# A change to a kernel

A Trainium2 kernel in Tile for eight cores. Each change is traced through the code before it is run; then its result is given, and at the end why.

## The inputs

From the reference program:

~~~python
D_MODEL = 1024
BATCH = 1
SEQ = 2048
DEPTH = 2
CHUNK = 64
HEAD_DIM = 64
ROPE_THETA = 10000.0
EPS = 1e-6
NEG_INF = -1e30
A_Q_HEADS = 8
A_KV_HEADS = 2
A_WINDOW = 128
A_WIN_CHUNKS = A_WINDOW // CHUNK
B_HEADS = 8
B_PREV_CHUNKS = 8
B_MAX_REL = 128
C_HEADS = 8
C_V_DIM = 2 * HEAD_DIM
Q_BLOCK = 128
A_Q = A_Q_HEADS * HEAD_DIM
A_KV = A_KV_HEADS * HEAD_DIM
A_W = A_Q
B_W = B_HEADS * HEAD_DIM
EVEN_IN = A_Q + 2 * A_KV + A_W + 4 * B_W
EVEN_MIX = A_W + B_W
C_QK = C_HEADS * 2 * HEAD_DIM
C_W = C_HEADS * C_V_DIM
ODD_IN = 2 * C_QK + 2 * C_W
N_EVEN = (DEPTH + 1) // 2
N_ODD = DEPTH // 2
EVEN_SIZES = (A_Q, A_KV, A_KV, A_W, B_W, B_W, B_W, B_W)
kernel_name = "chunk_causal_hybrid_swa_relbias_diffattn"
_drawn_inputs = setup_float32
def setup_float32(seed: int = 0) -> dict:
    key = jax.random.key(0)
    ks = jax.random.split(key, 24)
    f32 = jnp.float32
    def gain(k, shape):
        return jnp.ones(shape, f32) + 0.02 * jax.random.normal(k, shape, f32)
    return {
        "x": jax.random.normal(ks[0], (BATCH, SEQ, D_MODEL), f32),
        "ev_norm": gain(ks[1], (N_EVEN, D_MODEL)),
        "ev_w_in": jax.random.normal(ks[2], (N_EVEN, D_MODEL, EVEN_IN), f32) * D_MODEL ** -0.5,
        "ev_w_out": jax.random.normal(ks[3], (N_EVEN, EVEN_MIX, D_MODEL), f32) * EVEN_MIX ** -0.5,
        "ev_a_q_norm": gain(ks[4], (N_EVEN, HEAD_DIM)),
        "ev_a_k_norm": gain(ks[5], (N_EVEN, HEAD_DIM)),
        "ev_a_sinks": jax.random.normal(ks[6], (N_EVEN, A_Q_HEADS), f32),
        "ev_b_q_norm": gain(ks[7], (N_EVEN, HEAD_DIM)),
        "ev_b_k_norm": gain(ks[8], (N_EVEN, HEAD_DIM)),
        "ev_b_rel_bias": 0.5 * jax.random.normal(ks[9], (N_EVEN, B_HEADS, 2 * B_MAX_REL + 1), f32),
        "od_norm": gain(ks[10], (N_ODD, D_MODEL)),
        "od_w_in": jax.random.normal(ks[11], (N_ODD, D_MODEL, ODD_IN), f32) * D_MODEL ** -0.5,
        "od_w_out": jax.random.normal(ks[12], (N_ODD, C_W, D_MODEL), f32) * C_W ** -0.5,
        "od_q_norm": gain(ks[13], (N_ODD, HEAD_DIM)),
        "od_k_norm": gain(ks[14], (N_ODD, HEAD_DIM)),
        "od_lambda_q1": 0.1 * jax.random.normal(ks[15], (N_ODD, HEAD_DIM), f32),
        "od_lambda_k1": 0.1 * jax.random.normal(ks[16], (N_ODD, HEAD_DIM), f32),
        "od_lambda_q2": 0.1 * jax.random.normal(ks[17], (N_ODD, HEAD_DIM), f32),
        "od_lambda_k2": 0.1 * jax.random.normal(ks[18], (N_ODD, HEAD_DIM), f32),
        "od_subln": gain(ks[19], (N_ODD, C_V_DIM)),
    }
def setup_float32(seed=0):
    import zlib
    import numpy as np
    out = dict(_drawn_inputs(seed))
    spreads = {}
    factors = {'ev_norm': 8.0,
     'ev_a_q_norm': 8.0,
     'ev_a_k_norm': 8.0,
     'ev_a_sinks': 8.0,
     'ev_b_q_norm': 8.0,
     'ev_b_k_norm': 8.0,
     'ev_b_rel_bias': 2.875,
     'od_norm': 3.695,
     'od_q_norm': 7.012,
     'od_k_norm': 7.223,
     'od_lambda_q1': 2.692,
     'od_lambda_k1': 3.707,
     'od_lambda_q2': 2.876,
     'od_lambda_k2': 5.849,
     'od_subln': 8.0}
    for name, (base, spread) in spreads.items():
        noise = np.random.default_rng([zlib.crc32(name.encode()), seed]).standard_normal(out[name].shape)
        drawn = base * np.exp(spread * noise) if base else spread * noise
        out[name] = __import__('jax').numpy.asarray(drawn.astype(out[name].dtype))
    for name, factor in factors.items():
        out[name] = (out[name] * factor).astype(out[name].dtype)
    return out
def setup_inputs():
    return {k: jnp.asarray(v).astype(jnp.bfloat16) for k, v in setup_float32(0).items()}
~~~

## The kernel

This version passes the check below.

~~~python
import math
import numpy as np
import concourse.bass as bass
import concourse.tile as tile
from concourse import mybir
from concourse.masks import make_identity
F32 = mybir.dt.float32
F16 = mybir.dt.float16
BF16 = mybir.dt.bfloat16
ACT = mybir.ActivationFunctionType
ALU = mybir.AluOpType
AX = mybir.AxisListType
S, D, P, NT = 2048, 1024, 128, 16
EPS = 1e-6
BIG = 60000.0
GROUPS = [list(range(8))]
EVEN_OFF = dict(aq=0, ak=512, av=640, ag=768, bq=1280, bk=1792, bv=2304, bg=2816)
def input_shard_spec():
    eight = ("core_a", "core_b", "hbm")
    return {
        "ev_a_sinks": (None, eight),
        "ev_b_rel_bias": (None, eight, None),
    }
def _tables():
    inv = 1.0 / (10000.0 ** (np.arange(0, 64, 2, dtype=np.float32) / np.float32(64)))
    ang = np.arange(S, dtype=np.float32)[:, None] * inv[None, :].astype(np.float32)
    cos, sin = np.cos(ang).astype(np.float32), np.sin(ang).astype(np.float32)
    tok = lambda a: np.ascontiguousarray(a.reshape(NT, P, 32).transpose(1, 0, 2))
    ch = np.arange(S) // 64
    oh16 = (ch[None, :] % 16 == np.arange(16)[:, None]).astype(np.float32)
    oh32 = (ch[None, :] == np.arange(32)[:, None]).astype(np.float32)
    qa = np.zeros((16, S), np.float32)
    qb = np.zeros((32, S), np.float32)
    for t in range(NT):
        for cq in (2 * t, 2 * t + 1):
            cols = slice(cq * 64, cq * 64 + 64)
            okA = {(cq - j) % 16 for j in range(3)}
            okB = {(cq - j) % 16 for j in range(9)}
            for j in range(16):
                qa[j, cols] = 0.0 if j in okA else -BIG
                qb[j, cols] = 0.0 if j in okB else -BIG
            for c in range(2 * t - 8, 2 * t - 2):
                qb[16 + c % 16, cols] = 1.0
    qc = np.where(np.arange(32)[:, None] <= ch[None, :], 0.0, -BIG).astype(np.float32)
    auxA = np.stack([qa, oh16 * BIG], 1)
    auxB = np.stack([qb, np.concatenate([oh16 * BIG, oh16], 0)], 1)
    auxC = np.stack([qc, oh32 * BIG], 1)
    return tok(cos), tok(sin), auxA.astype(np.float16), auxB.astype(np.float16), auxC.astype(np.float16)
def kernel(tc, ins, outs):
    nc = tc.nc
    out = outs[0]
    cos_np, sin_np, auxA_np, auxB_np, auxC_np = _tables()
    cos_d = nc.inline_tensor(cos_np, name="cos_tab")
    sin_d = nc.inline_tensor(sin_np, name="sin_tab")
    auxA_d = nc.inline_tensor(auxA_np, name="aux_a")
    auxB_d = nc.inline_tensor(auxB_np, name="aux_b")
    auxC_d = nc.inline_tensor(auxC_np, name="aux_c")
    lam_init = 0.8 - 0.6 * math.exp(-0.3)
    V, A, G, PE = nc.vector, nc.scalar, nc.gpsimd, nc.tensor
    pid = nc.partition_id()
    from contextlib import ExitStack
    with ExitStack() as es:
        es.enter_context(nc.allow_non_contiguous_dma(reason="small gathers"))
        es.enter_context(nc.allow_low_precision(reason="fp16 operands"))
        cst = es.enter_context(tc.tile_pool(name="cst", bufs=1))
        wk = es.enter_context(tc.tile_pool(name="wk", bufs=3))
        sm = es.enter_context(tc.tile_pool(name="sm", bufs=6))
        l1s = ExitStack()
        l1p = l1s.enter_context(tc.tile_pool(name="l1p", bufs=1))
        xo = cst.tile([P, 2, D], BF16, name="xo")
        g1 = cst.tile([P, D], BF16, name="g1", tag="gd")
        nc.sync.dma_start(out=xo[:, 0, :], in_=ins["x"][0, bass.ds(pid * 128, 128), :])
        A.dma_start(out=g1[:], in_=ins["ev_norm"][0].partition_broadcast(P))
        nc.sync.dma_start(out=xo[:, 1, :], in_=ins["x"][0, bass.ds(pid * 128 + 1024, 128), :])
        w1 = cst.tile([P, 8, 512], BF16, name="w1")
        w1v = ins["ev_w_in"][0].rearrange("(k p) n -> p k n", p=P)
        kvh = (pid // 4) * 64
        hq = pid * 64
        secs = [("aq", hq), ("bq", hq), ("ak", kvh), ("bk", hq), ("av", kvh), ("bv", hq), ("ag", hq), ("bg", hq)]
        for j, (nm, off) in enumerate(secs):
            nc.sync.dma_start(out=w1[:, :, j * 64:(j + 1) * 64], in_=w1v[:, :, bass.ds(off + EVEN_OFF[nm], 64)])
        idb = cst.tile([P, P], BF16, name="idb")
        make_identity(nc, idb[:])
        idh = cst.tile([P, P], F16, name="idh")
        V.tensor_copy(idh[:], idb[:])
        mhalf = cst.tile([P, 64], F32, name="mhalf")
        V.memset(mhalf[:], -0.5)
        hT = [cst.tile([P, 1024], F16, name=f"hT{h}") for h in range(2)]
        yT = [cst.tile([P, 8, 128], F16, name=f"yT{h}") for h in range(2)]
        x2 = cst.tile([P, 2, D], F32, name="x2")
        def rms_scale(dst, ssq, inv_n, eps, n):
            t = sm.tile([P, n], F32, name="rms_t", tag=f"rms{n}")
            V.tensor_scalar(t[:], ssq, inv_n, eps, ALU.mult, ALU.add)
            G.tensor_tensor(dst, t[:], mhalf[:, 0:n], ALU.pow)
        def a2a(src, dst):
            with tc.collective(replica_groups=GROUPS, shared_outs=[dst[:]], sems=1) as cc:
                (recv,) = cc.sems
                inc = cc.remote_dma_broadcast_einops(dst[:], src[:], remote_sem=recv, rearrange="R p S c -> S p R c")
                cc.wait_inc(recv, inc, acquire=[dst[:]])
        def gather(src, dst):
            with tc.collective(replica_groups=GROUPS, shared_outs=[dst[:]], sems=1) as cc:
                (recv,) = cc.sems
                inc = cc.remote_dma_broadcast_einops(dst[:], src[:], remote_sem=recv, repeat="R p f -> S p R f")
                cc.wait_inc(recv, inc, acquire=[dst[:]])
        ps_ = es.enter_context(tc.tile_pool(name="ps1", bufs=1, space=bass.MemoryType.PSUM))
        class PS:
            def tile(self, shape, dt, name=None, tag=None):
                tag = tag or name
                return ps_.tile(shape, dt, name=name, tag=tag, bufs={"pj": 2, "S": 2}.get(tag, 1))
        ps = PS()
        def norm_gather(src, gain, h, dst):
            h16 = wk.tile([P, D], F16, name="h16", bufs=1)
            ss = sm.tile([P, 1], F32, name="ss2")
            A.activation(h16[:], src, ACT.Square, accum_out=ss[:])
            rs = sm.tile([P, 1], F32, name="rs2")
            rms_scale(rs[:], ss[:], 1.0 / D, EPS, 1)
            V.scalar_tensor_tensor(h16[:], src, rs[:], gain[:], ALU.mult, ALU.mult)
            th = ps.tile([P, 8, P], F16, name="thp", tag="pt")
            for k in range(8):
                PE.transpose(th[:, k, :], h16[:, k * P:(k + 1) * P], idh[:])
            A.copy(hT[h][:], th[:].rearrange("p k c -> p (k c)"))
            gather(hT[h], dst)
        hA1 = [cst.tile([P, 8, 1024], F16, name=f"hB{h}", tag=f"xh{h}") for h in range(2)]
        for h in range(2):
            norm_gather(xo[:, h, :], g1, h, hA1[h])
        def bload(ap1d, n, name):
            t = cst.tile([P, n], BF16, name=name)
            A.dma_start(out=t[:], in_=ap1d.partition_broadcast(P))
            return t
        gaq = bload(ins["ev_a_q_norm"][0], 64, "gaq")
        gak = bload(ins["ev_a_k_norm"][0], 64, "gak")
        gbq = bload(ins["ev_b_q_norm"][0], 64, "gbq")
        gbk = bload(ins["ev_b_k_norm"][0], 64, "gbk")
        gq2 = bload(ins["od_q_norm"][0], 64, "gq2")
        gk2 = bload(ins["od_k_norm"][0], 64, "gk2")
        cosT = cst.tile([P, NT, 32], F32, name="cosT", tag="yr0")
        sinT = cst.tile([P, NT, 32], F32, name="sinT", tag="yr1")
        nc.sync.dma_start(out=cosT[:], in_=cos_d[:])
        nc.sync.dma_start(out=sinT[:], in_=sin_d[:])
        QKa = l1p.tile([P, 2, S], F16, name="QKa")
        QKb = l1p.tile([P, 2, S], F16, name="QKb")
        Q1 = cst.tile([P, 2, S], F16, name="Q1")
        Q2 = cst.tile([P, 2, S], F16, name="Q2")
        G.memset(QKa[64:128], 0.0)
        G.memset(QKb[0:64], 0.0)
        nc.sync.dma_start(out=QKa[64:80], in_=auxA_d[:])
        nc.sync.dma_start(out=QKb[0:32], in_=auxB_d[:])
        rel = ins["ev_b_rel_bias"]
        T = nc.dram_tensor("rel_ext", [1, 384], BF16)
        r1 = rel[0, 0:1, :]
        nc.sync.dma_start(out=T[0:1, 0:256], in_=r1[:, 1:257])
        nc.sync.dma_start(out=T[0, 256:383].unsqueeze(1), in_=r1[0, 256:257].partition_broadcast(127))
        biasn = l1p.tile([P, 256], BF16, name="biasn")
        hk = wk.tile([P, 256], BF16, name="hk", tag="th")
        nc.sync.dma_start(out=hk[:], in_=bass.AP(T[:].tensor, 0, [[1, P], [1, 256]]))
        V.tensor_copy(biasn[:], hk[:, ::-1])
        cfb = cst.tile([P, 1], BF16, name="cfb")
        V.memset(cfb[:], 1.0)
        nc.sync.dma_start(out=cfb[16:32], in_=r1[0, 256:257].partition_broadcast(16))
        V.tensor_scalar(QKb[0:32, 0, :], QKb[0:32, 0, :], cfb[0:32], None, ALU.mult)
        sinkb = cst.tile([P, 1], BF16, name="sinkb")
        nc.sync.dma_start(out=sinkb[:], in_=ins["ev_a_sinks"][0].partition_broadcast(P))
        sink = cst.tile([P, 1], F32, name="sink")
        V.tensor_copy(sink[:], sinkb[:])
        nsk = cst.tile([P, 2], F32, name="nsk")
        V.memset(nsk[:], 3.0e38)
        V.tensor_scalar(nsk[:, 0:1], sinkb[:], -1.0, None, ALU.mult)
        def rope_tables(gq, gk, nm, pool):
            g = cst.tile([P, 2, 64], F32, name="gt" + nm)
            gn = cst.tile([P, 2, 64], F32, name="gn" + nm)
            V.tensor_scalar(g[:, 0, :], gq[:], 0.125, None, ALU.mult)
            V.tensor_copy(g[:, 1, :], gk[:])
            V.tensor_scalar(gn[:, :, 0:32], g[:, :, 32:64], -1.0, None, ALU.mult)
            V.tensor_copy(gn[:, :, 32:64], g[:, :, 0:32])
            c = pool.tile([P, NT, 2, 64], F32, name="C" + nm)
            s = pool.tile([P, NT, 2, 64], F32, name="Sn" + nm)
            for j in range(2):
                for tab, gg, dst in ((cosT, g, c), (sinT, gn, s)):
                    V.tensor_tensor(
                        dst[:, :, j, :].rearrange("p t (h d) -> p t h d", h=2),
                        tab[:].unsqueeze(2).to_broadcast([P, NT, 2, 32]),
                        gg[:, j, :].rearrange("p (h d) -> p h d", h=2).unsqueeze(1).to_broadcast([P, NT, 2, 32]),
                        ALU.mult)
            return c, s
        C1, S1 = rope_tables(gaq, gak, "1", l1p)
        gb = cst.tile([P, 2, 64], F32, name="gb")
        V.tensor_scalar(gb[:, 0, :], gbq[:], 0.125, None, ALU.mult)
        V.tensor_copy(gb[:, 1, :], gbk[:])
        w2 = cst.tile([P, 8, 512], BF16, name="w2")
        w2v = ins["od_w_in"][0].rearrange("(k p) n -> p k n", p=P)
        for j in range(4):
            nc.sync.dma_start(out=w2[:, :, j * 128:(j + 1) * 128], in_=w2v[:, :, bass.ds(pid * 128 + j * 1024, 128)])
        wo1 = cst.tile([P, 8, D], BF16, name="wo1", tag="wo")
        nc.sync.dma_start(out=wo1[0:64], in_=ins["ev_w_out"][0, 0:512, :].rearrange("(r p) n -> p r n", p=64))
        nc.sync.dma_start(out=wo1[64:128], in_=ins["ev_w_out"][0, 512:1024, :].rearrange("(r p) n -> p r n", p=64))
        g2 = cst.tile([P, D], BF16, name="g2", tag="gd")
        nc.sync.dma_start(out=g2[:], in_=ins["od_norm"][0].partition_broadcast(P))
        sub = bload(ins["od_subln"][0], 128, "sub")
        nc.sync.dma_start(out=Q1[64:96], in_=auxC_d[:])
        nc.sync.dma_start(out=Q2[0:32], in_=auxC_d[:])
        G.memset(Q1[96:128], 0.0)
        G.memset(Q2[32:64], 0.0)
        subs = cst.tile([P, 128], F32, name="subs")
        V.tensor_scalar(subs[:], sub[:], 0.5 * (1.0 - lam_init), None, ALU.mult)
        lqs = [bload(ins["od_lambda_" + n][0], 64, "l" + n) for n in ("q1", "k1", "q2", "k2")]
        lsum = cst.tile([P, 2], F32, name="lsum")
        ltmp = cst.tile([P, 64], F32, name="ltmp")
        for j in range(2):
            V.tensor_tensor(ltmp[:], lqs[2 * j][:], lqs[2 * j + 1][:], ALU.mult)
            V.tensor_reduce(lsum[:, j:j + 1], ltmp[:], AX.X, ALU.add)
        lexp = cst.tile([P, 2], F32, name="lexp")
        A.activation(lexp[:], lsum[:], ACT.Exp)
        nlam = cst.tile([P, 1], F32, name="nlam")
        V.tensor_tensor(nlam[:], lexp[:, 1:2], lexp[:, 0:1], ALU.subtract)
        V.tensor_scalar(nlam[:], nlam[:], -lam_init, None, ALU.add)
        yr = [cst.tile([P, 8, 128], F16, name=f"yr{h}", tag=f"yr{h}") for h in range(2)]
        V1 = l1p.tile([P, NT, 128], F16, name="V1")
        V2 = cst.tile([P, NT, 128], F16, name="V2")
        SG = cst.tile([P, NT, 128], F16, name="SG")
        hA = [cst.tile([P, 8, 1024], F16, name=f"hA{h}", tag=f"xh{h}") for h in range(2)]
        def qk_norm(pj, eps):
            sq = wk.tile([P, 256], F32, name="sq", bufs=2)
            A.activation(sq[:], pj[:, 0:256], ACT.Square)
            ss = sm.tile([P, 4], F32, name="ss")
            V.tensor_reduce(ss[:], sq[:].rearrange("p (g d) -> p g d", g=4), AX.X, ALU.add)
            rs = sm.tile([P, 4], F32, name="rs")
            rms_scale(rs[:], ss[:], 1.0 / 64, eps, 4)
            qn = wk.tile([P, 4, 64], F32, name="qn", bufs=2)
            V.tensor_tensor(qn[:], pj[:, 0:256].rearrange("p (g d) -> p g d", g=4),
                            rs[:].unsqueeze(2).to_broadcast([P, 4, 64]), ALU.mult)
            return qn
        def put_qk(ps, qk16, dlo, dhi, t):
            tq = ps.tile([P, 2, P], F16, name="tq", tag="x")
            for j in range(2):
                PE.transpose(tq[:, j, :], qk16[:, j * 128:(j + 1) * 128], idh[:])
            c = slice(t * P, (t + 1) * P)
            V.tensor_copy(dlo[0:64, :, c], tq[0:64])
            A.copy(dhi[64:128, :, c], tq[64:128])
        st = {}
        def proj1(t):
            pj = ps.tile([P, 512], F32, name="pj")
            for k in range(8):
                PE.matmul(pj[:], hA1[t // 8][:, t % 8, k * P:(k + 1) * P], w1[:, k, :], start=(k == 0), stop=(k == 7))
            qn = qk_norm(pj, EPS)
            A.activation(V1[:, t, :], pj[:, 256:384], ACT.Copy, scale=0.5)
            th = wk.tile([P, 128], F32, name="th")
            A.activation(th[:], pj[:, 384:512], ACT.Tanh, scale=0.5)
            sg = wk.tile([P, 128], F32, name="sg", bufs=4)
            V.scalar_tensor_tensor(sg[:], th[:], 1.0, pj[:, 384:512], ALU.add, ALU.mult)
            qk16 = wk.tile([P, 2, 2, 64], F16, name="qk16")
            q4 = qn[:].rearrange("p (a b) d -> p a b d", a=2)
            G.tensor_tensor(qk16[:, :, 1, :], q4[:, :, 1, :], gb[:], ALU.mult)
            t1 = wk.tile([P, 2, 64], F32, name="t1")
            t2 = wk.tile([P, 2, 64], F32, name="t2")
            G.tensor_tensor(t1[:], q4[:, :, 0, :], C1[:, t], ALU.mult)
            for h in range(2):
                G.tensor_tensor(t2[:, :, h * 32:h * 32 + 32], q4[:, :, 0, 32 - h * 32:64 - h * 32],
                                S1[:, t, :, h * 32:h * 32 + 32], ALU.mult)
            G.tensor_tensor(qk16[:, :, 0, :], t1[:], t2[:], ALU.add)
            st[t] = dict(sg=sg, qk=qk16)
        def turn1(t):
            put_qk(ps, st[t]["qk"][:].rearrange("p a b d -> p (a b d)"), QKa, QKb, t)
        def geom1(t):
            n0 = max(0, t - 1)
            nn = (t + 1 - n0) * P
            f0 = max(0, t - 4)
            nf = max(0, (t - 1 - f0)) * P
            return n0, nn, f0, nf, 256 - nn, 512 - nn, 512 + nf
        def score1(t):
            Sx = ps.tile([P, 1024], F32, name="Sx", tag="S")
            n0, nn, f0, nf, a0, b0, b1 = geom1(t)
            q = slice(t * P, (t + 1) * P)
            PE.matmul(Sx[:, a0:256], QKa[:, 0, q], QKa[:, 1, n0 * P:(t + 1) * P], start=True, stop=True)
            PE.matmul(Sx[:, b0:512], QKb[:, 0, q], QKb[:, 1, n0 * P:(t + 1) * P], start=True, stop=False)
            PE.matmul(Sx[:, b0:512], idb[:], biasn[:, 256 - nn:256], start=False, stop=True)
            if nf:
                PE.matmul(Sx[:, 512:b1], QKb[:, 0, q], QKb[:, 1, f0 * P:f0 * P + nf], start=True, stop=True)
            nm = sm.tile([P, 2], F32, name="nm")
            V.tensor_reduce(nm[:, 0:1], Sx[:, a0:256], AX.X, ALU.max, negate=True)
            V.tensor_reduce(nm[:, 1:2], Sx[:, b0:b1], AX.X, ALU.max, negate=True)
            V.tensor_tensor(nm[:], nm[:], nsk[:], ALU.min)
            p = wk.tile([P, 1024], F16, name="p1")
            l = sm.tile([P, 2], F32, name="l")
            es = sm.tile([P, 1], F32, name="es")
            A.activation(p[:, a0:256], Sx[:, a0:256], ACT.Exp, bias=nm[:, 0:1], accum_out=l[:, 0:1])
            A.activation(p[:, b0:b1], Sx[:, b0:b1], ACT.Exp, bias=nm[:, 1:2], accum_out=l[:, 1:2])
            A.activation(es[:], sink[:], ACT.Exp, bias=nm[:, 0:1])
            V.tensor_tensor(l[:, 0:1], l[:, 0:1], es[:], ALU.add)
            r = sm.tile([P, 2], F32, name="r")
            V.reciprocal(r[:], l[:])
            st[t].update(p=p, r=r)
        def mix1(t):
            n0, nn, f0, nf, a0, b0, b1 = geom1(t)
            p = st[t]["p"]
            cols = [a0 + i * P for i in range(nn // P)] + [b0 + i * P for i in range(nn // P)] + [512 + i * P for i in range(nf // P)]
            kts = [n0 + i for i in range(nn // P)] * 2 + [f0 + i for i in range(nf // P)]
            na = nn // P
            pt = ps.tile([P, 8, P], F16, name="pt")
            for i, c in enumerate(cols):
                PE.transpose(pt[:, i, :], p[:, c:c + P], idh[:])
            pts = wk.tile([P, 8, P], F16, name="pts")
            n = len(cols)
            A.copy(pts[:, 0:n, :], pt[:, 0:n, :])
            o = ps.tile([P, 128], F32, name="o", tag="x")
            for i in range(n):
                lo = 0 if i < na else 64
                PE.matmul(o[:, lo:lo + 64], pts[:, i, :], V1[:, kts[i], lo:lo + 64],
                          start=(i == 0 or i == na), stop=(i == na - 1 or i == n - 1))
            y = wk.tile([P, 128], F16, name="y1")
            r, sg = st[t]["r"], st[t]["sg"]
            for j in range(2):
                c = slice(j * 64, j * 64 + 64)
                V.scalar_tensor_tensor(y[:, c], o[:, c], r[:, j:j + 1], sg[:, c], ALU.mult, ALU.mult)
            st[t]["y"] = y
        def tail1(t):
            y = st.pop(t)["y"]
            ty = ps.tile([P, P], F16, name="ty", tag="x")
            PE.transpose(ty[:], y[:], idh[:])
            V.tensor_copy(yT[t // 8][:, t % 8, :], ty[:])
        def out1(h):
            for n in range(2):
                po = ps.tile([P, 512], F32, name="po", tag="pj")
                for k in range(8):
                    PE.matmul(po[:], yr[h][:, k, :], wo1[:, k, n * 512:(n + 1) * 512], start=(k == 0), stop=(k == 7))
                V.tensor_tensor(x2[:, h, n * 512:(n + 1) * 512], po[:], xo[:, h, n * 512:(n + 1) * 512], ALU.add)
            norm_gather(x2[:, h, :], g2, h, hA[h])
        rt2 = []
        def proj2(t):
            C2, S2 = rt2
            h, R = t // 8, t % 8
            pj = ps.tile([P, 512], F32, name="pj")
            for k in range(8):
                PE.matmul(pj[:], hA[h][:, R, k * P:(k + 1) * P], w2[:, k, :], start=(k == 0), stop=(k == 7))
            qn = qk_norm(pj, EPS)
            A.copy(V2[:, t, :], pj[:, 256:384])
            th = wk.tile([P, 128], F32, name="th")
            A.activation(th[:], pj[:, 384:512], ACT.Tanh, scale=0.5)
            sg = wk.tile([P, 128], F32, name="sg", bufs=4)
            V.scalar_tensor_tensor(sg[:], th[:], 1.0, pj[:, 384:512], ALU.add, ALU.mult)
            G.tensor_tensor(SG[:, t, :], sg[:], subs[:], ALU.mult)
            q4 = qn[:].rearrange("p (a b) d -> p a b d", a=2)
            t1 = wk.tile([P, 2, 2, 64], F32, name="u1", tag="t1")
            t2 = wk.tile([P, 2, 2, 64], F32, name="u2", tag="t2")
            bc = lambda a, n: a.unsqueeze(2).to_broadcast([P, 2, 2, n])
            V.tensor_tensor(t1[:], q4, bc(C2[:, t], 64), ALU.mult)
            for hh in range(2):
                G.tensor_tensor(t2[:, :, :, hh * 32:hh * 32 + 32], q4[:, :, :, 32 - hh * 32:64 - hh * 32],
                                bc(S2[:, t, :, hh * 32:hh * 32 + 32], 32), ALU.mult)
            qk16 = wk.tile([P, 256], F16, name="qk16b", tag="qk16")
            G.tensor_tensor(qk16[:], t1[:].rearrange("p a b d -> p (a b d)"), t2[:].rearrange("p a b d -> p (a b d)"), ALU.add)
            st[t] = dict(qk=qk16)
        def turn2(t):
            put_qk(ps, st.pop(t)["qk"][:], Q1, Q2, t)
        def run(stages, lo, hi):
            span = max(d for _, d in stages)
            for step in range(lo, hi + span):
                for f, d in stages:
                    if lo <= step - d < hi:
                        f(step - d)
        def turn_score1(t):
            turn1(t)
            score1(t)
        def mark1(t):
            tail1(t)
            if t % 8 == 7:
                a2a(yT[t // 8], yr[t // 8])
            if t == 3:
                rt2.extend(rope_tables(gq2, gk2, "2", cst))
            if t == 10:
                out1(0)
        run([(proj1, 0), (turn_score1, 1), (mark1, 3), (mix1, 2)], 0, NT)
        l1s.close()
        wo2 = cst.tile([P, 8, D], BF16, name="wo2", tag="wo")
        nc.sync.dma_start(out=wo2[:], in_=ins["od_w_out"][0].rearrange("(r p) n -> p r n", p=P))
        l2p = es.enter_context(tc.tile_pool(name="l2p", bufs=1, reuse_waits="tile"))
        wc = es.enter_context(tc.tile_pool(name="wc", bufs=2, reuse_waits="tile"))
        yT2 = [l2p.tile([P, 8, 128], F16, name=f"zT{h}") for h in range(2)]
        yr2 = [l2p.tile([P, 8, 128], F16, name=f"zr{h}") for h in range(2)]
        fin = [l2p.tile([P, D], BF16, name=f"fin{h}") for h in range(2)]
        s2 = {}
        def score2(i):
            n = i + 1
            chunks = [(c, min(n, c + 8)) for c in range(0, n, 8)]
            nch = len(chunks)
            q = slice(i * P, (i + 1) * P)
            pm = [wc.tile([P, S], F16, name=f"pm{m}") for m in range(2)]
            nm = sm.tile([P, 2, 2], F32, name="nm2")
            l = sm.tile([P, 2, 2], F32, name="l2")
            for ci, (k0, k1) in enumerate(chunks):
                for m, Q in enumerate((Q1, Q2)):
                    w = (k1 - k0) * P
                    Sx = ps.tile([P, 1024], F32, name="Sx", tag="S")
                    for c0 in range(0, w, 512):
                        c1 = min(w, c0 + 512)
                        PE.matmul(Sx[:, c0:c1], Q[:, 0, q], Q[:, 1, k0 * P + c0:k0 * P + c1], start=True, stop=True)
                    V.tensor_reduce(nm[:, m, ci:ci + 1], Sx[:, 0:w], AX.X, ALU.max, negate=True)
                    A.activation(pm[m][:, k0 * P:k1 * P], Sx[:, 0:w], ACT.Exp, bias=nm[:, m, ci:ci + 1],
                                 accum_out=l[:, m, ci:ci + 1])
            r = sm.tile([P, 2], F32, name="r2")
            if nch == 1:
                lt = l[:, :, 0]
            else:
                mn = sm.tile([P, 2], F32, name="mn")
                V.tensor_tensor(mn[:], nm[:, :, 0], nm[:, :, 1], ALU.min)
                df = sm.tile([P, 2, 2], F32, name="df")
                V.tensor_tensor(df[:], mn[:].unsqueeze(2).to_broadcast([P, 2, 2]), nm[:], ALU.subtract)
                al = sm.tile([P, 2, 2], F32, name="al")
                A.activation(al[:], df[:], ACT.Exp)
                la = sm.tile([P, 2, 2], F32, name="la")
                V.tensor_tensor(la[:], l[:], al[:], ALU.mult)
                ltt = sm.tile([P, 2], F32, name="ltt")
                V.tensor_tensor(ltt[:], la[:, :, 0], la[:, :, 1], ALU.add)
                lt = ltt[:]
            V.reciprocal(r[:], lt)
            be = sm.tile([P, 1], F32, name="be")
            V.scalar_tensor_tensor(be[:], lt[:, 0:1], nlam[:], r[:, 1:2], ALU.mult, ALU.mult)
            dg = []
            for ci in range(nch):
                d2 = wc.tile([P, P], F16, name=f"d2{ci}")
                if nch == 1:
                    d1 = idh
                    G.tensor_scalar(d2[:], idh[:], be[:], None, ALU.mult)
                else:
                    d1 = wc.tile([P, P], F16, name=f"d1{ci}")
                    G.tensor_scalar(d1[:], idh[:], al[:, 0, ci:ci + 1], None, ALU.mult)
                    G.tensor_scalar(d2[:], idh[:], al[:, 1, ci:ci + 1], be[:], ALU.mult, ALU.mult)
                dg.append((d1, d2))
            s2[i] = dict(pm=pm, dg=dg, r=r)
        def mix2(i):
            n = i + 1
            pm, dg = s2[i]["pm"], s2[i]["dg"]
            o = ps.tile([P, 128], F32, name="o", tag=("x", "pt")[i % 2])
            for g0 in range(0, n, 4):
                g1_ = min(n, g0 + 4)
                at = ps.tile([P, 4, P], F32, name="at", tag="pj")
                for k in range(g0, g1_):
                    d1, d2 = dg[k // 8]
                    PE.matmul(at[:, k - g0, :], pm[0][:, k * P:(k + 1) * P], d1[:], start=True, stop=False)
                    PE.matmul(at[:, k - g0, :], pm[1][:, k * P:(k + 1) * P], d2[:], start=False, stop=True)
                ats = wc.tile([P, 4, P], F16, name="ats", bufs=3)
                eng = A.copy if (g0 // 4) % 2 == 0 else V.tensor_copy
                eng(ats[:, 0:g1_ - g0], at[:, 0:g1_ - g0])
                for k in range(g0, g1_):
                    PE.matmul(o[:], ats[:, k - g0, :], V2[:, k, :], start=(k == 0), stop=(k == n - 1))
            s2[i]["o"] = o
        def tail2(i):
            d = s2.pop(i)
            o, r = d["o"], d["r"]
            jk = wc.tile([P, 128], F32, name="jk")
            ss = sm.tile([P, 1], F32, name="sso")
            A.activation(jk[:], o[:], ACT.Square, scale=r[:, 0:1], accum_out=ss[:])
            rs = sm.tile([P, 1], F32, name="rso")
            rms_scale(rs[:], ss[:], 1.0 / 128, EPS, 1)
            f = sm.tile([P, 1], F32, name="f")
            V.tensor_tensor(f[:], rs[:], r[:, 0:1], ALU.mult)
            y = wc.tile([P, 128], F16, name="y2")
            V.scalar_tensor_tensor(y[:], o[:], f[:], SG[:, i, :], ALU.mult, ALU.mult)
            ty = ps.tile([P, P], F16, name="ty2", tag=("x", "pt")[i % 2])
            PE.transpose(ty[:], y[:], idh[:])
            V.tensor_copy(yT2[i // 8][:, i % 8, :], ty[:])
        def out2(h):
            po = ps.tile([P, 1024], F32, name="po2", tag="S")
            for n in range(2):
                for k in range(8):
                    PE.matmul(po[:, n * 512:(n + 1) * 512], yr2[h][:, k, :], wo2[:, k, n * 512:(n + 1) * 512],
                              start=(k == 0), stop=(k == 7))
                V.tensor_tensor(fin[h][:, n * 512:(n + 1) * 512], po[:, n * 512:(n + 1) * 512],
                                x2[:, h, n * 512:(n + 1) * 512], ALU.add)
        def finish(h):
            out2(h)
            fa = cst.tile([P, 8, D], BF16, name=f"fa{h}", tag=f"xh{h}")
            gather(fin[h], fa)
            ov = out[0, h * 1024:(h + 1) * 1024, :].rearrange("(r p) d -> p r d", p=P)
            nc.sync.dma_start(out=ov, in_=fa[:])
        def attend2(order, after):
            for k in range(len(order) + 2):
                if k < len(order):
                    score2(order[k])
                if 1 <= k <= len(order):
                    mix2(order[k - 1])
                if k >= 2:
                    tail2(order[k - 2])
                if k in after:
                    after[k]()
        run([(proj2, 0), (turn2, 1)], 0, 4)
        out1(1)
        run([(proj2, 0), (turn2, 1)], 4, 8)
        attend2(list(range(8)), {})
        a2a(yT2[0], yr2[0])
        run([(proj2, 0), (turn2, 1)], 8, 16)
        attend2(list(range(15, 7, -1)), {3: lambda: finish(0)})
        a2a(yT2[1], yr2[1])
        finish(1)
~~~

## The check

Each version is built for the chip and then run in the instruction-level simulator with its race detector on. The run must end, and the outputs must be finite and agree with the reference within bounds. A version can fail by a data race, a semaphore race, a deadlock, NaN or inf, wrong values, a read of memory that it has not written, or a refusal by the build. The simulator fills memory that was never written with NaN and refuses most reads of bytes that still belong to an earlier tile. Tile gives a tile its slot at its first write; tiles of one tag take their slots in the order in which the code first writes them, while other ready work may be reordered; a deadlock over slots is found when the kernel is built.

## Change 1, to the kernel above

~~~diff
--- before.py
+++ after.py
@@ -108,13 +108,17 @@
                 tag = tag or name
                 return ps_.tile(shape, dt, name=name, tag=tag, bufs={"pj": 2, "S": 2}.get(tag, 1))
         ps = PS()
-        def norm_gather(src, gain, h, dst):
+        hn = {}
+        def norm(src, gain, h):
             h16 = wk.tile([P, D], F16, name="h16", bufs=1)
             ss = sm.tile([P, 1], F32, name="ss2")
             A.activation(h16[:], src, ACT.Square, accum_out=ss[:])
             rs = sm.tile([P, 1], F32, name="rs2")
             rms_scale(rs[:], ss[:], 1.0 / D, EPS, 1)
             V.scalar_tensor_tensor(h16[:], src, rs[:], gain[:], ALU.mult, ALU.mult)
+            hn[h] = h16
+        def spread(h, dst):
+            h16 = hn[h]
             th = ps.tile([P, 8, P], F16, name="thp", tag="pt")
             for k in range(8):
                 PE.transpose(th[:, k, :], h16[:, k * P:(k + 1) * P], idh[:])
@@ -122,7 +126,8 @@
             gather(hT[h], dst)
         hA1 = [cst.tile([P, 8, 1024], F16, name=f"hB{h}", tag=f"xh{h}") for h in range(2)]
         for h in range(2):
-            norm_gather(xo[:, h, :], g1, h, hA1[h])
+            norm(xo[:, h, :], g1, h)
+            spread(h, hA1[h])
         def bload(ap1d, n, name):
             t = cst.tile([P, n], BF16, name=name)
             A.dma_start(out=t[:], in_=ap1d.partition_broadcast(P))
@@ -141,8 +146,8 @@
         QKb = l1p.tile([P, 2, S], F16, name="QKb")
         Q1 = cst.tile([P, 2, S], F16, name="Q1")
         Q2 = cst.tile([P, 2, S], F16, name="Q2")
-        G.memset(QKa[64:128], 0.0)
-        G.memset(QKb[0:64], 0.0)
+        V.memset(QKa[64:128], 0.0)
+        V.memset(QKb[0:64], 0.0)
         nc.sync.dma_start(out=QKa[64:80], in_=auxA_d[:])
         nc.sync.dma_start(out=QKb[0:32], in_=auxB_d[:])
         rel = ins["ev_b_rel_bias"]
@@ -151,7 +156,7 @@
         nc.sync.dma_start(out=T[0:1, 0:256], in_=r1[:, 1:257])
         nc.sync.dma_start(out=T[0, 256:383].unsqueeze(1), in_=r1[0, 256:257].partition_broadcast(127))
         biasn = l1p.tile([P, 256], BF16, name="biasn")
-        hk = wk.tile([P, 256], BF16, name="hk", tag="th")
+        hk = wk.tile([P, 256], BF16, name="hk", tag="th", bufs=2)
         nc.sync.dma_start(out=hk[:], in_=bass.AP(T[:].tensor, 0, [[1, P], [1, 256]]))
         V.tensor_copy(biasn[:], hk[:, ::-1])
         cfb = cst.tile([P, 1], BF16, name="cfb")
@@ -198,8 +203,8 @@
         sub = bload(ins["od_subln"][0], 128, "sub")
         nc.sync.dma_start(out=Q1[64:96], in_=auxC_d[:])
         nc.sync.dma_start(out=Q2[0:32], in_=auxC_d[:])
-        G.memset(Q1[96:128], 0.0)
-        G.memset(Q2[32:64], 0.0)
+        V.memset(Q1[96:128], 0.0)
+        V.memset(Q2[32:64], 0.0)
         subs = cst.tile([P, 128], F32, name="subs")
         V.tensor_scalar(subs[:], sub[:], 0.5 * (1.0 - lam_init), None, ALU.mult)
         lqs = [bload(ins["od_lambda_" + n][0], 64, "l" + n) for n in ("q1", "k1", "q2", "k2")]
@@ -237,29 +242,61 @@
             V.tensor_copy(dlo[0:64, :, c], tq[0:64])
             A.copy(dhi[64:128, :, c], tq[64:128])
         st = {}
-        def proj1(t):
-            pj = ps.tile([P, 512], F32, name="pj")
-            for k in range(8):
+        rt2 = []
+        def live(t):
+            return 0 <= t < NT
+        def project1(t, ks):
+            if not live(t):
+                return
+            if ks[0] == 0:
+                st[t] = dict(pj=ps.tile([P, 512], F32, name="pj"))
+            pj = st[t]["pj"]
+            for k in ks:
                 PE.matmul(pj[:], hA1[t // 8][:, t % 8, k * P:(k + 1) * P], w1[:, k, :], start=(k == 0), stop=(k == 7))
-            qn = qk_norm(pj, EPS)
-            A.activation(V1[:, t, :], pj[:, 256:384], ACT.Copy, scale=0.5)
-            th = wk.tile([P, 128], F32, name="th")
-            A.activation(th[:], pj[:, 384:512], ACT.Tanh, scale=0.5)
-            sg = wk.tile([P, 128], F32, name="sg", bufs=4)
-            V.scalar_tensor_tensor(sg[:], th[:], 1.0, pj[:, 384:512], ALU.add, ALU.mult)
+        def squares1(t):
+            if not live(t):
+                return
+            d = st[t]
+            d["sq"] = wk.tile([P, 256], F32, name="sq", bufs=2)
+            A.activation(d["sq"][:], d["pj"][:, 0:256], ACT.Square)
+        def gates1(t):
+            if not live(t):
+                return
+            d = st[t]
+            A.activation(V1[:, t, :], d["pj"][:, 256:384], ACT.Copy, scale=0.5)
+            d["th"] = wk.tile([P, 128], F32, name="th", bufs=2)
+            A.activation(d["th"][:], d["pj"][:, 384:512], ACT.Tanh, scale=0.5)
+            ss = sm.tile([P, 4], F32, name="ss")
+            V.tensor_reduce(ss[:], d["sq"][:].rearrange("p (g d) -> p g d", g=4), AX.X, ALU.add)
+            d["rs"] = sm.tile([P, 4], F32, name="rs")
+            rms_scale(d["rs"][:], ss[:], 1.0 / 64, EPS, 4)
+        def swish1(t):
+            if not live(t):
+                return
+            d = st[t]
+            d["sg"] = wk.tile([P, 128], F32, name="sg", bufs=6)
+            V.scalar_tensor_tensor(d["sg"][:], d["th"][:], 1.0, d["pj"][:, 384:512], ALU.add, ALU.mult)
+        def rotate1(t):
+            if not live(t):
+                return
+            d = st[t]
+            qn = wk.tile([P, 4, 64], F32, name="qn", bufs=2)
+            V.tensor_tensor(qn[:], d["pj"][:, 0:256].rearrange("p (g d) -> p g d", g=4),
+                            d["rs"][:].unsqueeze(2).to_broadcast([P, 4, 64]), ALU.mult)
             qk16 = wk.tile([P, 2, 2, 64], F16, name="qk16")
             q4 = qn[:].rearrange("p (a b) d -> p a b d", a=2)
             G.tensor_tensor(qk16[:, :, 1, :], q4[:, :, 1, :], gb[:], ALU.mult)
-            t1 = wk.tile([P, 2, 64], F32, name="t1")
-            t2 = wk.tile([P, 2, 64], F32, name="t2")
+            t1 = wk.tile([P, 2, 64], F32, name="t1", bufs=2)
+            t2 = wk.tile([P, 2, 64], F32, name="t2", bufs=2)
             G.tensor_tensor(t1[:], q4[:, :, 0, :], C1[:, t], ALU.mult)
             for h in range(2):
                 G.tensor_tensor(t2[:, :, h * 32:h * 32 + 32], q4[:, :, 0, 32 - h * 32:64 - h * 32],
                                 S1[:, t, :, h * 32:h * 32 + 32], ALU.mult)
             G.tensor_tensor(qk16[:, :, 0, :], t1[:], t2[:], ALU.add)
-            st[t] = dict(sg=sg, qk=qk16)
+            d["qk"] = qk16
         def turn1(t):
-            put_qk(ps, st[t]["qk"][:].rearrange("p a b d -> p (a b d)"), QKa, QKb, t)
+            if live(t):
+                put_qk(ps, st[t]["qk"][:].rearrange("p a b d -> p (a b d)"), QKa, QKb, t)
         def geom1(t):
             n0 = max(0, t - 1)
             nn = (t + 1 - n0) * P
@@ -267,64 +304,94 @@
             nf = max(0, (t - 1 - f0)) * P
             return n0, nn, f0, nf, 256 - nn, 512 - nn, 512 + nf
         def score1(t):
+            if not live(t):
+                return
+            n0, nn, f0, nf, a0, b0, b1 = geom1(t)
             Sx = ps.tile([P, 1024], F32, name="Sx", tag="S")
-            n0, nn, f0, nf, a0, b0, b1 = geom1(t)
             q = slice(t * P, (t + 1) * P)
             PE.matmul(Sx[:, a0:256], QKa[:, 0, q], QKa[:, 1, n0 * P:(t + 1) * P], start=True, stop=True)
             PE.matmul(Sx[:, b0:512], QKb[:, 0, q], QKb[:, 1, n0 * P:(t + 1) * P], start=True, stop=False)
             PE.matmul(Sx[:, b0:512], idb[:], biasn[:, 256 - nn:256], start=False, stop=True)
             if nf:
                 PE.matmul(Sx[:, 512:b1], QKb[:, 0, q], QKb[:, 1, f0 * P:f0 * P + nf], start=True, stop=True)
+            st[t]["S"] = Sx
+        def peaks1(t):
+            if not live(t):
+                return
+            n0, nn, f0, nf, a0, b0, b1 = geom1(t)
+            Sx = st[t]["S"]
             nm = sm.tile([P, 2], F32, name="nm")
             V.tensor_reduce(nm[:, 0:1], Sx[:, a0:256], AX.X, ALU.max, negate=True)
             V.tensor_reduce(nm[:, 1:2], Sx[:, b0:b1], AX.X, ALU.max, negate=True)
             V.tensor_tensor(nm[:], nm[:], nsk[:], ALU.min)
-            p = wk.tile([P, 1024], F16, name="p1")
-            l = sm.tile([P, 2], F32, name="l")
-            es = sm.tile([P, 1], F32, name="es")
+            st[t]["nm"] = nm
+        def exps1(t):
+            if not live(t):
+                return
+            n0, nn, f0, nf, a0, b0, b1 = geom1(t)
+            d = st[t]
+            Sx, nm = d["S"], d["nm"]
+            d["p"] = p = wk.tile([P, 1024], F16, name="p1", bufs=2)
+            d["l"] = l = sm.tile([P, 2], F32, name="l")
+            d["es"] = es = sm.tile([P, 1], F32, name="es")
             A.activation(p[:, a0:256], Sx[:, a0:256], ACT.Exp, bias=nm[:, 0:1], accum_out=l[:, 0:1])
             A.activation(p[:, b0:b1], Sx[:, b0:b1], ACT.Exp, bias=nm[:, 1:2], accum_out=l[:, 1:2])
             A.activation(es[:], sink[:], ACT.Exp, bias=nm[:, 0:1])
-            V.tensor_tensor(l[:, 0:1], l[:, 0:1], es[:], ALU.add)
-            r = sm.tile([P, 2], F32, name="r")
-            V.reciprocal(r[:], l[:])
-            st[t].update(p=p, r=r)
+        def sums1(t):
+            if not live(t):
+                return
+            d = st[t]
+            V.tensor_tensor(d["l"][:, 0:1], d["l"][:, 0:1], d["es"][:], ALU.add)
+            d["r"] = sm.tile([P, 2], F32, name="r")
+            V.reciprocal(d["r"][:], d["l"][:])
+        def flip1(t):
+            if not live(t):
+                return
+            n0, nn, f0, nf, a0, b0, b1 = geom1(t)
+            d = st[t]
+            cols = [a0 + i * P for i in range(nn // P)] + [b0 + i * P for i in range(nn // P)] + [512 + i * P for i in range(nf // P)]
+            d["pt"] = ps.tile([P, 8, P], F16, name="pt")
+            for i, c in enumerate(cols):
+                PE.transpose(d["pt"][:, i, :], d["p"][:, c:c + P], idh[:])
+        def land1(t):
+            if not live(t):
+                return
+            n0, nn, f0, nf, a0, b0, b1 = geom1(t)
+            n = 2 * (nn // P) + nf // P
+            d = st[t]
+            d["pts"] = wk.tile([P, 8, P], F16, name="pts", bufs=2)
+            A.copy(d["pts"][:, 0:n, :], d["pt"][:, 0:n, :])
         def mix1(t):
+            if not live(t):
+                return
             n0, nn, f0, nf, a0, b0, b1 = geom1(t)
-            p = st[t]["p"]
-            cols = [a0 + i * P for i in range(nn // P)] + [b0 + i * P for i in range(nn // P)] + [512 + i * P for i in range(nf // P)]
+            d = st[t]
             kts = [n0 + i for i in range(nn // P)] * 2 + [f0 + i for i in range(nf // P)]
-            na = nn // P
-            pt = ps.tile([P, 8, P], F16, name="pt")
-            for i, c in enumerate(cols):
-                PE.transpose(pt[:, i, :], p[:, c:c + P], idh[:])
-            pts = wk.tile([P, 8, P], F16, name="pts")
-            n = len(cols)
-            A.copy(pts[:, 0:n, :], pt[:, 0:n, :])
+            na, n = nn // P, len(kts)
             o = ps.tile([P, 128], F32, name="o", tag="x")
             for i in range(n):
                 lo = 0 if i < na else 64
-                PE.matmul(o[:, lo:lo + 64], pts[:, i, :], V1[:, kts[i], lo:lo + 64],
+                PE.matmul(o[:, lo:lo + 64], d["pts"][:, i, :], V1[:, kts[i], lo:lo + 64],
                           start=(i == 0 or i == na), stop=(i == na - 1 or i == n - 1))
-            y = wk.tile([P, 128], F16, name="y1")
-            r, sg = st[t]["r"], st[t]["sg"]
+            d["y"] = y = wk.tile([P, 128], F16, name="y1")
             for j in range(2):
                 c = slice(j * 64, j * 64 + 64)
-                V.scalar_tensor_tensor(y[:, c], o[:, c], r[:, j:j + 1], sg[:, c], ALU.mult, ALU.mult)
-            st[t]["y"] = y
+                V.scalar_tensor_tensor(y[:, c], o[:, c], d["r"][:, j:j + 1], d["sg"][:, c], ALU.mult, ALU.mult)
         def tail1(t):
+            if not live(t):
+                return
             y = st.pop(t)["y"]
             ty = ps.tile([P, P], F16, name="ty", tag="x")
             PE.transpose(ty[:], y[:], idh[:])
             V.tensor_copy(yT[t // 8][:, t % 8, :], ty[:])
         def out1(h):
+            po = ps.tile([P, 1024], F32, name="po", tag="S")
             for n in range(2):
-                po = ps.tile([P, 512], F32, name="po", tag="pj")
+                c = slice(n * 512, (n + 1) * 512)
                 for k in range(8):
-                    PE.matmul(po[:], yr[h][:, k, :], wo1[:, k, n * 512:(n + 1) * 512], start=(k == 0), stop=(k == 7))
-                V.tensor_tensor(x2[:, h, n * 512:(n + 1) * 512], po[:], xo[:, h, n * 512:(n + 1) * 512], ALU.add)
-            norm_gather(x2[:, h, :], g2, h, hA[h])
-        rt2 = []
+                    PE.matmul(po[:, c], yr[h][:, k, :], wo1[:, k, c], start=(k == 0), stop=(k == 7))
+                V.tensor_tensor(x2[:, h, c], po[:, c], xo[:, h, c], ALU.add)
+            norm(x2[:, h, :], g2, h)
         def proj2(t):
             C2, S2 = rt2
             h, R = t // 8, t % 8
@@ -333,14 +400,14 @@
                 PE.matmul(pj[:], hA[h][:, R, k * P:(k + 1) * P], w2[:, k, :], start=(k == 0), stop=(k == 7))
             qn = qk_norm(pj, EPS)
             A.copy(V2[:, t, :], pj[:, 256:384])
-            th = wk.tile([P, 128], F32, name="th")
+            th = wk.tile([P, 128], F32, name="th", bufs=2)
             A.activation(th[:], pj[:, 384:512], ACT.Tanh, scale=0.5)
-            sg = wk.tile([P, 128], F32, name="sg", bufs=4)
+            sg = wk.tile([P, 128], F32, name="sg", bufs=6)
             V.scalar_tensor_tensor(sg[:], th[:], 1.0, pj[:, 384:512], ALU.add, ALU.mult)
             G.tensor_tensor(SG[:, t, :], sg[:], subs[:], ALU.mult)
             q4 = qn[:].rearrange("p (a b) d -> p a b d", a=2)
-            t1 = wk.tile([P, 2, 2, 64], F32, name="u1", tag="t1")
-            t2 = wk.tile([P, 2, 2, 64], F32, name="u2", tag="t2")
+            t1 = wk.tile([P, 2, 2, 64], F32, name="u1", tag="t1", bufs=2)
+            t2 = wk.tile([P, 2, 2, 64], F32, name="u2", tag="t2", bufs=2)
             bc = lambda a, n: a.unsqueeze(2).to_broadcast([P, 2, 2, n])
             V.tensor_tensor(t1[:], q4, bc(C2[:, t], 64), ALU.mult)
             for hh in range(2):
@@ -357,18 +424,34 @@
                 for f, d in stages:
                     if lo <= step - d < hi:
                         f(step - d)
-        def turn_score1(t):
-            turn1(t)
-            score1(t)
-        def mark1(t):
-            tail1(t)
-            if t % 8 == 7:
-                a2a(yT[t // 8], yr[t // 8])
-            if t == 3:
-                rt2.extend(rope_tables(gq2, gk2, "2", cst))
-            if t == 10:
+        def step1(s):
+            gates1(s - 1)
+            tail1(s - 6)
+            project1(s, (0, 1))
+            swish1(s - 1)
+            land1(s - 5)
+            turn1(s - 2)
+            project1(s, (2, 3, 4))
+            score1(s - 3)
+            exps1(s - 4)
+            rotate1(s - 1)
+            mix1(s - 5)
+            peaks1(s - 3)
+            sums1(s - 4)
+            if s == 16:
                 out1(0)
-        run([(proj1, 0), (turn_score1, 1), (mark1, 3), (mix1, 2)], 0, NT)
+            if s == 17:
+                spread(0, hA[0])
+            project1(s, (5, 6, 7))
+            squares1(s)
+            flip1(s - 4)
+            if s == 13:
+                a2a(yT[0], yr[0])
+        with tc.manual_schedule(engines={mybir.EngineType.PE, mybir.EngineType.Activation, mybir.EngineType.DVE, mybir.EngineType.Pool}):
+            for s_ in range(NT + 6):
+                step1(s_)
+        rt2.extend(rope_tables(gq2, gk2, "2", cst))
+        a2a(yT[1], yr[1])
         l1s.close()
         wo2 = cst.tile([P, 8, D], BF16, name="wo2", tag="wo")
         nc.sync.dma_start(out=wo2[:], in_=ins["od_w_out"][0].rearrange("(r p) n -> p r n", p=P))
@@ -484,6 +567,7 @@
                     after[k]()
         run([(proj2, 0), (turn2, 1)], 0, 4)
         out1(1)
+        spread(1, hA[1])
         run([(proj2, 0), (turn2, 1)], 4, 8)
         attend2(list(range(8)), {})
         a2a(yT2[0], yr2[0])
~~~

### Trace

1. The diff, hunk by hunk.
 - `norm_gather` splits into `norm` (fills `h16`, stored in `hn[h]`) and `spread` (transposes into `thp`, tag `pt`, then `hT[h]` and the gather).
 - Four memsets on `QKa`, `QKb`, `Q1`, `Q2` move from Pool to DVE.
 - `hk` and `th` share tag `th` with `bufs=2`; `t1`/`t2` also 2, `p1` and `pts` 2, `sg` 6.
 - Layer 1 is cut into `project1`, `squares1`, `gates1`, `swish1`, `rotate1`, `turn1`, `score1`, `peaks1`, `exps1`, `sums1`, `flip1`, `land1`, `mix1`, `tail1`.
 - `out1` uses one two-bank `po` of tag `S` and only calls `norm`.
 - `step1(s)` runs 22 times inside `tc.manual_schedule` over PE, Activation, DVE and Pool; `a2a(yT[0], yr[0])` at s=13, `out1(0)` at 16, `spread(0, hA[0])` at 17.
 - `rt2.extend(rope_tables(gq2, gk2, "2", cst))` and `a2a(yT[1], yr[1])` move behind the loop; `spread(1, hA[1])` follows `out1(1)`.

2. Memsets. The DMAs `QKa[64:80]`, `QKb[0:32]` still follow the memsets of the same tiles, and the Q1/Q2 memsets cover 96:128 and 32:64, beside the DMA rows 64:96 and 0:32. DVE may write fp16 in SBUF. Every row is written before `score1` reads it. Closed.

3. `norm` and `spread`. Is `h16`, `bufs=1`, overwritten before its transposes? Startup order is norm(0), spread(0), norm(1), spread(1); later norm(0) at s=16, spread(0) at s=17, then norm(1), spread(1). The next writer always comes after the previous reader. Closed.

4. Order of data in the steps, tile t.
 - `project1` and `squares1` at step t; `gates1`, `swish1`, `rotate1` at t+1; `turn1` at t+2; `score1` and `peaks1` at t+3; `exps1`, `sums1`, `flip1` at t+4; `land1`, `mix1` at t+5; `tail1` at t+6.
 - First trips: s=0 only projects tile 0; s=1 reads `d["sq"]` made at the end of s=0; s=2 turns the `qk` of `rotate1(0)` from s=1; s=3 scores tile 0.
 - Middle, s=10: score1(7), exps1(6), mix1(5), tail1(4).
 - Last, s=21: tail1(15) alone.
 - Each dictionary entry exists before use, and `st.pop` comes at t+6. Closed.

5. PSUM space: `pj` 2 banks, `S` 2×2, `pt` 1, `x` 1: 8 of 8, unchanged.
 - `pj(s)` is first written in step s; `pj(s-2)` was last read by `rotate1` in step s-1. Two slots suffice.
 - Tag `x` goes ty, tq, o within a step, each evacuated by lines written before the next.
 - `pt(s-5)` is copied by `land1` before `flip1(s-4)`; at s=17 `thp` lies between land1(12) and flip1(13).
 - Does the projection group, left open over other matmuls, lose its bits? It has its own bank, and the Trainium skill's PSUM page confines `first_mm` clearing to the output's bank and quadrants. Closed.

6. Tag `S` at s=16. S(13) was written by score1(13) and is read by exps1(13) only at s=17. `po` takes the slot freed by exps1(12), earlier in step 16. At s=17 score1(14) comes before exps1(13); a slot is free because the DVE adds of `out1(0)` have released `po`, and slots come from a free pool. Closed.

7. SBUF rotation. `sg` lives from step t+1 to t+5, five at once against six slots. `p1` is written and transposed in one step. `qk16` spans two steps against three slots; `pts` and `th` one step; `y1` one boundary. The smaller counts save more than `sg` adds, so space does not grow.

8. What does `a2a(yT[0], yr[0])` at s=13 write? The source is ready: tail1(7) ran at the start of step 13. The destination is `yr[0]`, declared `tag=f"yr{h}"`, in `cst` with `bufs=1`. The same tag holds `cosT = cst.tile([P, NT, 32], F32, name="cosT", tag="yr0")`. So `yr[0]` gets its slot only once every accessor of `cosT` has run.

9. Who reads `cosT`? `rope_tables` reads it for table "1" before the loop and for table "2" through `V.tensor_tensor(dst..., tab[:]...)`. Before the change the second call stood at `t == 3`, ahead of the a2a at t=7. Now it stands after all 22 steps. Hence the write of `yr[0]` at s=13 waits for DVE instructions written after step 21.

10. Can the loop reach its end without that write? At s=16 `out1(0)` has `PE.matmul(po[:, c], yr[h][:, k, :], ...)`, which needs the a2a. The DVE adds into `x2` need these matmuls, and every later DVE line of the block follows them in manual order. If DVE keeps the written order, the ring is: rope "2" on DVE, after the x2 add on DVE, after the PE matmul, after the a2a, after the release of `cosT`, after rope "2".

11. Could rope "2" be moved ahead of the block, since `gq2`, `gk2` and the two tables are ready early? An ordinary scheduler could fill idle DVE time with it. The block names DVE among its manually ordered engines, which points to written order there. Whether later instructions may enter the block is not shown. `sinT` and `yr[1]` do not suffer: the second a2a is written after the rope.

12. Remaining places. `hA[0]` reuses `xh0`, last read by project1(7) at s=7, before the gather at s=17. `hA[1]` is gathered after step 15 reads `hA1[1]`. `fin`, `fa` and layer 2 are untouched.

13. Weighing: data order, banks and rotation hold. One place where written order contradicts slot order is tag `yr0`: a new tile is written at s=13 while the old one still has a reader behind the loop. With DVE pinned, this should appear as a slot deadlock at build time; only hoisting rope "2" out of its place would escape it, and then `yr[0]` would be the riskiest access of a passing version.

Verdict before the run: it deadlocks (chance of passing: 22 in 100).

### Result

The version passed the check.

## Why change 1 passed

A near version was refused by the build:

~~~text
AssertionError: In a pool, same tags must have the same bufs, align_bytes and offset, but bufs 2 != 3 or align_bytes 32 != 32 or offset None != None for th
~~~

From that version to this one (the hunks that bear on the fault; 7 others are left out):

~~~diff
--- before.py
+++ after.py
@@ -152,5 +157,5 @@
         nc.sync.dma_start(out=T[0, 256:383].unsqueeze(1), in_=r1[0, 256:257].partition_broadcast(127))
         biasn = l1p.tile([P, 256], BF16, name="biasn")
-        hk = wk.tile([P, 256], BF16, name="hk", tag="th")
+        hk = wk.tile([P, 256], BF16, name="hk", tag="th", bufs=2)
         nc.sync.dma_start(out=hk[:], in_=bass.AP(T[:].tensor, 0, [[1, P], [1, 256]]))
         V.tensor_copy(biasn[:], hk[:, ::-1])
@@ -395,12 +401,12 @@
             qn = qk_norm(pj, EPS)
             A.copy(V2[:, t, :], pj[:, 256:384])
-            th = wk.tile([P, 128], F32, name="th")
+            th = wk.tile([P, 128], F32, name="th", bufs=2)
             A.activation(th[:], pj[:, 384:512], ACT.Tanh, scale=0.5)
-            sg = wk.tile([P, 128], F32, name="sg", bufs=4)
+            sg = wk.tile([P, 128], F32, name="sg", bufs=6)
             V.scalar_tensor_tensor(sg[:], th[:], 1.0, pj[:, 384:512], ALU.add, ALU.mult)
             G.tensor_tensor(SG[:, t, :], sg[:], subs[:], ALU.mult)
             q4 = qn[:].rearrange("p (a b) d -> p a b d", a=2)
-            t1 = wk.tile([P, 2, 2, 64], F32, name="u1", tag="t1")
-            t2 = wk.tile([P, 2, 2, 64], F32, name="u2", tag="t2")
+            t1 = wk.tile([P, 2, 2, 64], F32, name="u1", tag="t1", bufs=2)
+            t2 = wk.tile([P, 2, 2, 64], F32, name="u2", tag="t2", bufs=2)
             bc = lambda a, n: a.unsqueeze(2).to_broadcast([P, 2, 2, n])
             V.tensor_tensor(t1[:], q4, bc(C2[:, t], 64), ALU.mult)
~~~

The rule comes from the message: every tile of one tag in a pool must ask for the same `bufs`. The change lowers `d["th"] = wk.tile([P, 128], F32, name="th", bufs=2)`, while `wk` defaults to 3. Tag `th` is also asked for by `hk` and by `proj2`.

The near version left `hk = wk.tile([P, 256], BF16, name="hk", tag="th")` and the `th` of `proj2` at the default, and the build stopped with "bufs 2 != 3" for `th`. The pair is likely `hk` and the `th` of `gates1`, since `proj2` is called later. Now all three say `bufs=2`, and `proj2` likewise agrees on `sg` (6) and on `t1` and `t2` (2), which would have clashed next (not run). In the kernel before the change, all requests for `th` took the default.

The other weak place is tag `yr0`: `yr[0]` is written by the transfer at s=13, before the code of table "2" that reads `cosT`. The second `rope_tables` needs only `cosT`, `sinT`, `gq2`, `gk2` and fresh `gt2`, `gn2`, `C2`, `Sn2` slots, nothing from the loop. The pass shows that no slot cycle arose; likely these reads were placed early.

On a chip. No chip run of this version is shown, and a pass in the simulator leaves that open.

The trace in hindsight. Steps 10 and 13 went wrong. Step 11 asked whether table "2" could run ahead of the block and left that open, and step 13 still forecast a deadlock from the ring of step 10. The ring in step 10 needs the edge "rope "2" on DVE, after the x2 add on DVE", yet `rt2.extend(rope_tables(gq2, gk2, "2", cst))` is printed outside `with tc.manual_schedule(...)`, and its operands are all ready before the loop. Ready work may be reordered, so an order inside the block did not establish that edge. The wait on the transfer supplies none either: it holds no engine itself.

Step 7 compared slot counts with lifetimes but never compared `bufs` across the requests of one tag, though step 1 had noted that `hk` and `th` share a tag. Collecting the printed `wk.tile` calls for `th`, `sg`, `t1` and `t2` would have closed the risk that the near version hit. Step 12 is false where it calls layer 2 untouched: the diff changes the `bufs` of `th`, `sg`, `t1` and `t2` in `proj2`, the very requests that must agree with those of layer 1. The bank, lifetime and step counts in steps 4 to 7 hold on recount.

To carry over. When a change alters `bufs` on one tile, compare every request of that tag, including those under another name and in a later layer. Before calling a slot cycle, show that each edge is forced, above all for ready instructions written outside a manually ordered block.
